# A change to a kernel

A Trainium2 kernel in raw Bass. Each change is traced through the code before it is run; then its result is given, and at the end why.

## The inputs

From the reference program:

~~~python
D_MODEL = 1024
BATCH = 1
SEQ = 512
DEPTH = 2
CHUNK = 64
N_HEADS_DN = 8
HEAD_DIM_DN = 128
KEY_WIDTH = N_HEADS_DN * HEAD_DIM_DN
SHORT_CONV = 4
CONV_CH = D_MODEL
DW_WIDTH = 31
D_FF = 2816
IN_COLS = 4 * KEY_WIDTH + 2 * N_HEADS_DN + 2 * CONV_CH + 2 * D_MODEL
EPS = 1e-6
kernel_name = 'hybrid_gdn_conformer_macaron_trunk'
_drawn_inputs = setup_inputs
def setup_inputs(seed: int = 0) -> dict:
    key = jax.random.key(seed)
    ks = jax.random.split(key, 24)
    def nrm(k, shape, scale):
        return jax.random.normal(k, shape, jnp.float32) * scale
    def gain(k, shape):
        return 1.0 + 0.02 * jax.random.normal(k, shape, jnp.float32)
    dt = jnp.exp(jax.random.uniform(ks[9], (DEPTH, N_HEADS_DN), jnp.float32,
                                    minval=float(np.log(1e-3)), maxval=float(np.log(1e-1))))
    return {
        'x': nrm(ks[0], (BATCH, SEQ, D_MODEL), 1.0),
        'ffn1_norm': gain(ks[1], (DEPTH, D_MODEL)),
        'ffn1_w_gate': nrm(ks[2], (DEPTH, D_MODEL, D_FF), D_MODEL ** -0.5),
        'ffn1_w_up': nrm(ks[3], (DEPTH, D_MODEL, D_FF), D_MODEL ** -0.5),
        'ffn1_w_down': nrm(ks[4], (DEPTH, D_FF, D_MODEL), D_FF ** -0.5),
        'mix_norm': gain(ks[5], (DEPTH, D_MODEL)),
        'w_in': nrm(ks[6], (DEPTH, D_MODEL, IN_COLS), D_MODEL ** -0.5),
        'qkv_conv_w': nrm(ks[7], (DEPTH, SHORT_CONV, 3 * KEY_WIDTH), SHORT_CONV ** -0.5),
        'a_log': jnp.log(jax.random.uniform(ks[8], (DEPTH, N_HEADS_DN), jnp.float32,
                                            minval=1.0, maxval=16.0)),
        'dt_bias': dt + jnp.log(-jnp.expm1(-dt)),
        'head_norm': gain(ks[10], (DEPTH, HEAD_DIM_DN)),
        'w_a_out': nrm(ks[11], (DEPTH, KEY_WIDTH, D_MODEL), KEY_WIDTH ** -0.5),
        'dw_conv_w': nrm(ks[12], (DEPTH, DW_WIDTH, CONV_CH), DW_WIDTH ** -0.5),
        'dw_conv_b': nrm(ks[13], (DEPTH, CONV_CH), 0.02),
        'conv_norm': gain(ks[14], (DEPTH, CONV_CH)),
        'w_b_out': nrm(ks[15], (DEPTH, CONV_CH, D_MODEL), CONV_CH ** -0.5),
        'w_o': nrm(ks[16], (DEPTH, D_MODEL, D_MODEL), D_MODEL ** -0.5),
        'ffn2_norm': gain(ks[17], (DEPTH, D_MODEL)),
        'ffn2_w_gate': nrm(ks[18], (DEPTH, D_MODEL, D_FF), D_MODEL ** -0.5),
        'ffn2_w_up': nrm(ks[19], (DEPTH, D_MODEL, D_FF), D_MODEL ** -0.5),
        'ffn2_w_down': nrm(ks[20], (DEPTH, D_FF, D_MODEL), D_FF ** -0.5),
        'final_norm': gain(ks[21], (D_MODEL,)),
    }
def setup_inputs(seed=0):
    import zlib
    import numpy as np
    out = dict(_drawn_inputs(seed))
    spreads = {}
    factors = {'ffn1_norm': 4.189,
     'mix_norm': 3.152,
     'head_norm': 24.451,
     'dw_conv_b': 11.435,
     'conv_norm': 36.358,
     'ffn2_norm': 15.62,
     'final_norm': 20.375}
    for name, (base, spread) in spreads.items():
        noise = np.random.default_rng([zlib.crc32(name.encode()), seed]).standard_normal(out[name].shape)
        drawn = base * np.exp(spread * noise) if base else spread * noise
        out[name] = __import__('jax').numpy.asarray(drawn.astype(out[name].dtype))
    for name, factor in factors.items():
        out[name] = (out[name] * factor).astype(out[name].dtype)
    return out
~~~

## The kernel

This version passes the check below. Parts that the changes do not touch are left out, as marked.

~~~python
from contextlib import ExitStack
import numpy as np
import concourse.bass as bass
from concourse import mybir
from concourse.alu_op_type import AluOpType as ALU
P = 128
DEPTH, SEQ, D, FF, HEADS = 2, 512, 1024, 2816, 8
KT = D // P
FT = FF // P
NC = SEQ // P
TAPS, SC = 31, 4
CONV = TAPS + 1
# ... lines 13 to 26 left out
I_ID, I_INCL, I_M1T, I_CAP, I_LV = 0, 1, 2, 3, 4
LEVELS = 6
N_CONST = I_LV + LEVELS
AB_V, AB_G = 15, 13
HS_G, HS_GC, HS_NEG, HS_BETA, HS_KD, HS_GL, HS_N = 0, 1, 2, 3, 4, 5, 6
# ... lines 32 to 40 left out
        self.sem, self.names, self.at, self.n = sem, names, {x: i + 1 for i, x in enumerate(names)}, 0
        assert len(self.at) == len(names)
    def step(self, name):
        assert self.names[self.n % len(self.names)] == name, (name, self.names[self.n % len(self.names)])
        self.n += 1
        return self.sem, 1
    def after(self, rnd, name):
        return (rnd + 1) * len(self.names) + self.at[name]
PE_ORDER = "H H gr kt H kk kq H so H H H x2t vt H H H xt0 y0 H H fb xy0".split()
for _l in range(1, LEVELS):
    PE_ORDER += ("H H H " if _l < LEVELS - 1 else "H H H H ").split() + f"xt{_l} y{_l} H H H xy{_l}".split()
PE_ORDER += "H H H xtf H H H vn0 H H os0".split()
for _c in range(1, NC):
    PE_ORDER += f"H H p{_c} H H vn{_c} H H H os{_c}".split()
# ... lines 55 to 61 stand in the diff
DVE_STEPS += ["vn0", "s0"]
# ... lines 63 to 69 stand in the diff
ACT_STEPS += ["XF", "XTF", "qsq"]
POOL_STEPS = ["qd", "rk"]
ACT_DENSE = ["q_raw", "q_tap", "k_raw", "k_tap", "v_raw", "v_tap", "g_th", "val", "gt_th"]
DVE_DENSE = ["dcol", "q1", "q2", "q3", "k1", "k2", "k3", "v1", "v2", "v3"]
def trunk(nc, x, params_in, ffn1_w_gate, ffn1_w_up, ffn1_w_down, w_in, w_ab, a_log, dt_bias, head_norm, w_a_out, w_b_out, w_o,
          ffn2_w_gate, ffn2_w_up, ffn2_w_down, consts, out):
    ds = bass.ds
    with ExitStack() as ctx:
        place = [(nc.sbuf_base + 63) // 64 * 64]
        def sb(name, shape, dt=F32):
            t = nc.alloc_sbuf_tensor_at(name, [P, *shape], dt, offset=place[0])
            place[0] += (4 * int(np.prod(shape)) + 63) // 64 * 64
            return t
        cst = sb("cst", [N_CONST, P])
        ident = cst[:, I_ID, :]
        incl = cst[:, I_INCL, :]
# ... lines 86 to 93 left out
        kd = sb("kd", [SEQ])
# ... lines 95 to 98 left out
        nrm = sb("nrm", [4, NC])
        pw = sb("pw", [2, NC])
# ... lines 101 to 113 left out
        o_hi = sb("o_hi", [HEADS, SEQ], F32R)
        o_lo = sb("o_lo", [HEADS, SEQ], F32R)
# ... lines 116 to 129 left out
        (qT, kT, dec, thv, attn, qd, NT, X, XT, Y) = (
            sb(n, [SEQ]) for n in "qT kT dec thv attn qd NT X XT Y".split())
        valb, gth, sgn, sgc, og = hf[0], hf[1], sqb[0], sqb[1], ssq
        S, R, VN = (sb(n, [P]) for n in ("S", "R", "VN"))
        hsc = sb("hsc", [HEADS, HS_N, NC])
        hs = sb("hs", [HS_N, NC])
        sm = sb("sm", [7, NC])
        ksum = sb("ksum", [NC])
# ... lines 138 to 141 left out
        ab = sb("ab", [NC, 16])
        abT = sb("abT", [SEQ])
        abw = sb("abw", [8, HEADS, NC])
        alb = sb("alb", [2, HEADS])
# ... lines 146 to 149 left out
        mg = sb("mg", [KT, SEQ])
        assert place[0] <= delta_at
        place[0] = delta_at
        c_lo = sb("c_lo", [KT, SEQ], F32R)
        cth = [sb(f"cth{i}", [SEQ]) for i in range(2)]
        assert max(place[0], ffn_end, dn_end) <= nc.sbuf_usable_end, (place[0], ffn_end, dn_end, nc.sbuf_usable_end)
        place[0] = c_at
        c_hi = sb("c_hi", [KT, SEQ], F32R)
        place[0] = arena
        mg_hi = sb("mg_hi", [KT, SEQ], F32R)
        mg_lo = sb("mg_lo", [KT, SEQ], F32R)
# ... lines 161 to 166 stand in the diff
        ident_in = sem("ident_in")
        x_in = [sem(f"x_in{k}") for k in range(KT)]
        half_hi = sem("half_hi")
        half_lo = sem("half_lo")
        init = sem("init")
        raw_landed = [sem(f"raw_landed{s}") for s in range(SLOTS)]
        hi_done = sem("hi_done")
        lo_v = sem("lo_v")
        neg_done = sem("neg_done")
        neg_seen = sem("neg_seen")
        lo_g = [sem(f"lo_g{s}") for s in range(SLOTS)]
        used = sem("used")
        x_upd = sem("x_upd")
        sq_done = sem("sq_done")
        ssq_done = sem("ssq_done")
        stat = sem("stat")
        var_done = sem("var_done")
        rs_done = sem("rs_done")
        bc = sem("bc")
# ... lines 186 to 191 stand in the diff
        hlo_v = sem("hlo_v")
        silu_done = sem("silu_done")
        gs_done = sem("gs_done")
        ub_done = sem("ub_done")
        hx_done = sem("hx_done")
        rinv_done = sem("rinv_done")
        prod_done = sem("prod_done")
        acthi_done = sem("acthi_done")
        actlo_done = sem("actlo_done")
        par_in = sem("par_in")
        par_done = sem("par_done")
# ... lines 203 to 236 left out
        pe_dn = Steps(sem("pe_dn"), PE_STEPS)
        ve_dn = Steps(sem("ve_dn"), DVE_STEPS)
        ac_dn = Steps(sem("ac_dn"), ACT_STEPS)
# ... lines 240 to 249 left out
        X_TILES = 8 + 24 * DEPTH
        def chunked(t):
            return t[:, :].rearrange("p (c i) -> p c i", c=NC)
        def each_chunk(i):
            return cst[:, i:i + 1, :].broadcast_to([P, NC, P])
# ... lines 255 to 260 left out
        NO = [(t, i) for t in (Y, dec, thv) for i in range(2)]
        def side(h):
            return slice(h * HALF, h * HALF + HALF)
        def whole(col):
            return col.broadcast_to([P, P])
        @block.sync
        def _(sp):
# ... lines 268 to 271 left out
            def unit(Rd, own, mine, c, src, kts=KT):
                if mine is not None:
                    if mine is lo_g:
# ... lines 275 to 279 left out
            def ffn_units(l, w_gate, w_up, w_down, r_f, v_f, r_d, v_d):
# ... lines 281 to 292 left out
                if first:
                    sp.dma_start(cst[:, 1:, :], consts[:, 1:, :]).then_inc(const_in, 16)
                if l < DEPTH - 1 and r_f == R_F2:
# ... lines 296 to 305 left out
            for l in range(DEPTH):
# ... lines 307 to 316 left out
                sp.dma_start(alb[:, 0, :], a_log[ds(l, 1), :].broadcast_to([P, HEADS])).then_inc(wab_in, 16)
                sp.dma_start(alb[:, 1, :], dt_bias[ds(l, 1), :].broadcast_to([P, HEADS])).then_inc(wab_in, 16)
# ... lines 319 to 343 left out
        def _(pe):
            def mm(o, a, b, start=True, stop=True, **kw):
                return nc.tensor.matmul(o, a, b, start=start, stop=stop, **kw)
            def three(bk, slot, kk, a_hi, a_lo, k, first, last, only=None):
                w = slice(kk * P, kk * P + P)
                r = None
                for j, (wt, at) in enumerate(((w_hi, a_hi), (w_hi, a_lo), (w_lo, a_hi))):
                    if only is None or only == j:
                        r = mm(bank[bk][:, :], wt[slot][:, w], at[:, k, :], start=first and j == 0, stop=last and j == 2)
                return r
            def norm_stats(rn, bk=6):
                pe.wait_ge(ssq_done, rn * 7 + 7)
                for c in range(NC):
                    m = mm(bank[bk][:, c:c + 1], ssq[:, c * P:c * P + P], ones[:, 0:1])
                m.then_inc(stat, 1)
            def norm_spread(nf, bk=7):
                pe.wait_ge(rs_done, nf + 1)
                for c in range(NC):
                    m = nc.tensor.transpose(bank[bk][:, c * P:c * P + P], whole(nrm[:, 1, c:c + 1]), ident)
                m.then_inc(bc, 1)
            def ffn(l, w, r_f, v_f, r_d, v_d, nrm_i, nf, base_upd):
# ... lines 365 to 391 left out
                end = w == 1 and l == DEPTH - 1
# ... lines 393 to 409 left out
                def seven_stats():
                    pe.wait_ge(ssq_done, 3 * DEPTH * 7 + 6)
# ... lines 412 to 416 left out
                def last_spread(h):
                    pe.wait_ge(fin_rs, h + 1)
                    for c in range(2 * h, 2 * h + 2):
                        m = nc.tensor.transpose(bank[2 + h][:, c * P:c * P + P], whole(nrm[:, 1, c:c + 1]), ident)
# ... lines 421 to 455 left out
            for n in (4, 4, 2, 2, 4):
                mm(bank[7][:, 0:n * P], ones[:, :], ones.rearrange("p (c i) -> p c i", c=1).broadcast_to([P, n, P]))
            pe.wait_ge(ident_in, 16)
            pe.wait_ge(init, 3)
            for l in range(DEPTH):
# ... lines 461 to 467 left out
                def ab_turn():
                    pe.wait_ge(ab_v, l * AB_V + 1)
                    for c in range(NC):
                        m = mm(bank[1][:, c * 16:c * 16 + 16], abT[0:16, c * P:c * P + P], cst[0:16, I_ID, 0:16])
# ... lines 472 to 477 left out
                def dense_half(s, Rg, c0, rd):
                    t, part = divmod(s, HALVES)
                    slot = (c0 + t) % SLOTS
                    if part == 0:
# ... lines 482 to 485 left out
                        if t < 2:
                            last = l * 8 + 7 if rd is None else rd - 1
                            pe.wait_ge(ac_ds.sem, ac_ds.after(last, ("val", "gt_th")[t]))
                        elif rd is None:
# ... lines 490 to 505 left out
                def each(o, a, b, name):
                    for c in range(NC):
                        m = mm(o[:, c * P:c * P + P], a[:, c * P:c * P + P], b[:, c * P:c * P + P])
                    m.then_inc(*pe_dn.step(name))
                def turn(o, a, name):
                    for c in range(NC):
                        m = nc.tensor.transpose(o[:, c * P:c * P + P], a[:, c * P:c * P + P], ident)
                    m.then_inc(*pe_dn.step(name))
                def stage(name, rn):
                    def ve(n, r=rn):
                        pe.wait_ge(ve_dn.sem, ve_dn.after(r, n))
                    def ac(n, r=rn):
                        pe.wait_ge(ac_dn.sem, ac_dn.after(r, n))
                    if name == "gr":
# ... lines 520 to 526 stand in the diff
                    elif name == "kk":
                        each(bank[2], kT, kT, name)
                    elif name == "kq":
                        ve("qT")
                        each(bank[3], kT, qT, name)
                    elif name == "vt":
                        ve("vT")
                        pe.wait_ge(ve_tl.sem, ve_tl.after(rn - 1, "og"))
                        turn(bank[4], va, name)
                    elif name == "x2t":
                        ve("x2T")
                        ac("eg")
                        for c in range(NC):
                            t = slice(c * P, c * P + P)
                            m = mm(bank[0][:, t], XT[:, t], ident, start=(c == 0), stop=(c == NC - 1), is_transpose=True)
                        m.then_inc(*pe_dn.step(name))
                    elif name[0] == "y":
                        lv = int(name[1:])
                        ac(f"n{lv}")
                        ac(f"XE{lv}")
# ... lines 547 to 549 left out
                        m.then_inc(*pe_dn.step(name))
                    elif name[:2] == "xy":
                        pass
                    elif name == "xtf":
                        ve("attnT")
                        ac("XF")
                        turn(bank[3], X, name)
                    elif name[:2] == "xt":
                        ac(f"XO{name[2:]}")
                        for q in range(2):
                            m = nc.tensor.transpose(bank[2][:, q * P:q * P + P], X[:, q * P:q * P + P], ident)
                        m.then_inc(*pe_dn.step(name))
                    elif name[:2] == "vn":
                        c = int(name[2:])
                        ac("vs")
                        if c:
                            ve(f"r{c}")
                        else:
                            ac("XTF")
                        mm(bank[1][:, 0:P], XT[:, c * P:c * P + P], (R[:, :] if c else vs[:, 0:P])).then_inc(*pe_dn.step(name))
                    elif name[:2] == "os":
                        c = int(name[2:])
                        t = slice(c * P, c * P + P)
                        ve(f"vn{c}")
                        pe.wait_ge(po_dn.sem, po_dn.after(rn, "qd"))
                        if c:
                            mm(bank[4][:, t], S[:, :], qd[:, t], stop=False)
                        m = mm(bank[4][:, t], VN[:, :], attn[:, t], start=(c == 0))
                        if c < NC - 1:
                            m = mm(bank[2][:, 0:P], kd[:, t], VN[:, :])
                        m.then_inc(*pe_dn.step(name))
                    elif name[0] == "p":
                        c = int(name[1:])
                        ve(f"s{c - 1}")
                        mm(bank[0][:, 0:P], kT[:, c * P:c * P + P], S[:, :]).then_inc(*pe_dn.step(name))
                def tail(name, rn):
                    if name == "so":
                        pe.wait_ge(po_tl.sem, po_tl.after(rn, "sum"))
                        pe.wait_ge(ve_tl.sem, ve_tl.after(rn - 1, "oF"))
                        for c in range(NC):
                            m = mm(bank[5][:, c:c + 1], attn[:, c * P:c * P + P], ones[:, 0:1])
                    else:
                        pe.wait_ge(po_tl.sem, po_tl.after(rn, "rs"))
                        for c in range(NC):
                            m = nc.tensor.transpose(bank[5][:, c * P:c * P + P], whole(sm[:, 5, c:c + 1]), ident)
                    m.then_inc(*pe_tl.step(name))
                def xy(lv, rn):
                    pe.wait_ge(ac_dn.sem, ac_dn.after(rn, f"XT{lv}"))
                    pe.wait_ge(ve_dn.sem, ve_dn.after(rn, f"yd{lv}"))
                    even = alternate(bank[0], lv, 0)
                    nb = P // (2 << lv)
                    for q in range(2):
                        m = mm(even[:, q * nb:q * nb + nb, :], XT[:, q * P:q * P + P], YD[:, q * P:q * P + P].rearrange("p (b s) -> p b s", s=2 << lv),
# ... lines 603 to 608 stand in the diff
                        stage(name, rn)
                def head(dense, rn, before=True):
                    s = 0
                    for name in PE_ORDER:
                        if name == "H":
                            dense_half(s, *dense)
                            s += 1
                            if rn is None:
                                if s == HALVES // 2 + 3:
                                    norm_stats(l * 3 + 1, 2)
                                elif s == HALVES + 3:
                                    norm_spread(l * 4 + 1, 3)
# ... lines 621 to 626 left out
                        elif rn is None:
# ... lines 628 to 642 left out
                for c in range(NC):
# ... lines 644 to 650 left out
                for m_ in range(PRE):
                    c = 2 * PRE + m_
                    first_unit(c)
                    for k in range(KT - 1):
                        if m_ == 0 and k == 4:
                            pe.wait_ge(gate_done, l * (2 * PRE) + 5)
                            pe.wait_ge(rs_done, l * 4 + 3)
                            for q in range(NC):
                                m = nc.tensor.transpose(bank[6][:, q * P:q * P + P], whole(nrm[:, 1, q:q + 1]), ident)
                            m.then_inc(bc, 1)
                        if m_ == 0 and k == 6:
                            pe.wait_ge(var_done, l * 4 + 3)
                            tail("so", last)
                        if m_ == 1 and k == 4:
                            tail("fb", last)
# ... lines 666 to 702 left out
        def _(act):
            def hi(Rd, c, residue=False):
                act.wait_ge(raw_landed[c % SLOTS], Rd * 16 + 16 * (c // SLOTS + 1))
                act.wait_ge(used, Rd * 4 + (c + 1))
                nc.scalar.activation(w_hi[c % SLOTS][:, :], raw[c % SLOTS][:, :], ACT.Copy).then_inc(hi_done, 1)
                if residue:
                    negative(c)
            def negative(c):
                nc.scalar.activation(w_lo[c % SLOTS][:, :], raw[c % SLOTS][:, :], ACT.Copy, scale=-1.0).then_inc(neg_done, 1)
# ... lines 712 to 717 left out
            def norm_hi(l, ks):
                for k in ks:
                    act.wait_ge(hf_done, l * 8 + (k + 1))
                    nc.scalar.activation(g_hi[:, k, :], hb[k % 4][:, :], ACT.Copy).then_inc(ghi_done, 1)
            def x_hi(k, row):
                nc.scalar.activation(h_hi[:, k, :], xT[:, k, :], ACT.Copy, scale=pcol[:, k, row:row + 1]).then_inc(hhi_done, 1)
            def ffn(l, w, r_f, r_d, nrm_i, upd0):
                end = w == 1 and l == DEPTH - 1
                def weigh(k, t):
                    nc.scalar.activation(xT[:, k, t], xT[:, k, t], ACT.Copy, scale=pcol[:, k, PR_FIN:PR_FIN + 1]).then_inc(fin_w, 1)
# ... lines 728 to 742 left out
                for i in range(2):
                    for c in range(12):
# ... lines 745 to 747 left out
                        if c % 3 == 2:
                            m = 4 * i + c // 3
                            if end and m == KT - 1:
                                act.wait_ge(ssq_done, 3 * DEPTH * 7 + 5)
# ... lines 752 to 768 left out
            act.dma_start(cst[:, 0:1, :], consts[:, 0:1, :]).then_inc(ident_in, 16)
# ... lines 770 to 776 left out
            def hi_halves(c):
                act.wait_ge(raw_landed[c], 16)
                act.wait_ge(used, c + 1)
                nc.scalar.activation(w_hi[c][:, 0:UNIT // 2], raw[c][:, 0:UNIT // 2], ACT.Copy).then_inc(half_hi, 1)
                nc.scalar.activation(w_hi[c][:, UNIT // 2:], raw[c][:, UNIT // 2:], ACT.Copy).then_inc(hi_done, 1)
            act.wait_ge(init, 3)
            nc.scalar.activation(nrm[:, 2:4, :], pw[:, :, :], ACT.Copy, scale=pw[:, 1, 0:1])
# ... lines 784 to 793 left out
            for l in range(DEPTH):
                ffn(l, 0, R_F1, R_D1, 0, 8)
                act.wait_ge(wab_in, l * 64 + 64)
                nc.scalar.activation(wab_hi[:, :, :], wab_raw[:, :, :], ACT.Copy).then_inc(abhi_done, 1)
                def ab_first():
                    act.wait_ge(ab_v, l * AB_V + 4)
                    nc.scalar.activation(abw[:, 1, :, :], abw[:, 1, :, :], ACT.Exp, scale=-1.0).then_inc(ab_a, 1)
                    nc.scalar.activation(abw[:, 5, :, :].rearrange("p h c -> p c h"), ab[:, :, 8:16], ACT.Tanh, scale=0.5).then_inc(ab_a, 1)
                def ab_exps():
                    act.wait_ge(ab_v, l * AB_V + AB_G + 1)
                    act.wait_ge(ab_pe, l * 3 + 3)
                    nc.scalar.activation(abw[:, 2, :, :], hsc[:, :, HS_GC, :], ACT.Exp).then_inc(ab_a, 1)
                    nc.scalar.activation(hsc[:, :, HS_KD, :], abw[:, 0, :, :], ACT.Exp).then_inc(ab_a, 1)
                    nc.scalar.activation(hsc[:, :, HS_GL, :], abw[:, 3, :, :], ACT.Exp).then_inc(ab_a, 1)
                def dense_steps(t, Rd, c0, rd):
# ... lines 809 to 816 left out
                    if rd is None:
                        if t == 0:
                            act.wait_ge(ve_dn.sem, ve_dn.after(l * 8 + 7, "vT"))
                            act.wait_ge(pe_dn.sem, pe_dn.after(l * 8 + 7, "vt"))
                        m = t // 2 + PRE * (t % 2)
                        nc.scalar.activation(mg[:, m, :], bk[:, :], ACT.Tanh, scale=0.5).then_inc(gate_done, 1)
                    elif t < 3:
                        n, dst, acc = (("q", q_raw, qa), ("k", k_raw, ka), ("v", v_raw, va))[t]
                        act.wait_ge(ve_ds.sem, ve_ds.after(rd - 1, f"{n}3"))
                        nc.scalar.activation(dst[:, SC - 1:], bk[:, :], ACT.Copy).then_inc(*ac_ds.step(f"{n}_raw"))
                        act.wait_ge(ve_dn.sem, ve_dn.after(rd - 1, f"{n}T"))
                        if n == "v":
                            act.wait_ge(pe_dn.sem, pe_dn.after(rd - 1, "vt"))
                        act.wait_ge(ve_ds.sem, ve_ds.after(rd, "dcol"))
                        w = PR_QKV + 3 * (SC - 1) + t
                        nc.scalar.activation(acc[:, :], bk[:, :], ACT.Copy, scale=dcol[:, w:w + 1]).then_inc(*ac_ds.step(f"{n}_tap"))
# ... lines 833 to 835 left out
                    elif t == 4:
                        act.wait_ge(ve_cr.sem, ve_cr.after(rd - 1, "craw"))
                        nc.scalar.activation(valb[:, :], bk[:, :], ACT.Copy).then_inc(*ac_ds.step("val"))
# ... lines 839 to 847 left out
                def first_head(dense):
# ... lines 849 to 854 left out
                    nc.scalar.activation(alb[:, 0, :], alb[:, 0, :], ACT.Exp).then_inc(ab_a, 1)
# ... lines 856 to 870 left out
                def silu_halves(rd):
                    act.wait_ge(pe_dn.sem, pe_dn.after(rd - 1, "xtf"))
                    act.wait_ge(ve_ds.sem, ve_ds.after(rd, "k3"))
                    nc.scalar.activation(Y[:, :], ka[:, :], ACT.Tanh).then_inc(*ac_dn.step("thk"))
                    nc.scalar.activation(X[:, :], qa[:, :], ACT.Tanh).then_inc(*ac_dn.step("thq"))
                def front(rn):
                    act.wait_ge(pe_dn.sem, pe_dn.after(rn - 1, "vn3"))
                    nc.scalar.activation(chunked(XT), each_chunk(I_ID), ACT.Copy).then_inc(*ac_dn.step("XTI"))
                    act.wait_ge(ve_ds.sem, ve_ds.after(rn, "v3"))
                    nc.scalar.activation(thv[:, :], va[:, :], ACT.Tanh).then_inc(*ac_dn.step("thv"))
                def head(dense, rn, held):
                    Rd, c0, rd = dense
                    gates = rd is None
                    def ve(n, r=rn):
                        act.wait_ge(ve_dn.sem, ve_dn.after(r, n))
                    def pe_(n, r=rn):
                        act.wait_ge(pe_dn.sem, pe_dn.after(r, n))
                    def halves(lv):
                        pe_(f"xy{lv - 1}" if lv else "x2t")
                        nc.scalar.activation(packed(X, 0, lv), alternate(bank[0], lv, 1), ACT.Copy).then_inc(*ac_dn.step(f"XO{lv}"))
                        nc.scalar.activation(packed(X, 1, lv), alternate(bank[0], lv, 0), ACT.Copy).then_inc(*ac_dn.step(f"XE{lv}"))
                    def turned(lv):
                        pe_(f"xt{lv}")
                        nc.scalar.activation(XT[:, 0:2 * P], bank[2][:, 0:2 * P], ACT.Copy).then_inc(*ac_dn.step(f"XT{lv}"))
                    def odd_columns(lv):
                        nc.scalar.activation(packed(*NO[lv], lv), alternate(NT, lv, 1), ACT.Copy).then_inc(*ac_dn.step(f"n{lv}"))
                    def squares(*ms):
# ... lines 898 to 913 stand in the diff
                    hi(*held)
                    halves(0)
                    negative(held[1])
                    turned(0)
                    ve("vT")
                    odd_columns(4)
                    act.wait_ge(ve_tl.sem, ve_tl.after(rn - 1, "og"))
                    act.wait_ge(ve_sg.sem, ve_sg.after(rn, "sg"))
                    nc.scalar.activation(sgc[:, :], sgn[:, :], ACT.Copy).then_inc(*ac_dn.step("sgc"))
                    halves(1)
                    turned(1)
                    dense_steps(0, *dense)
                    ve("attnT")
# ... lines 927 to 941 left out
                    pe_("vt")
                    act.wait_ge(ac_dn.sem, ac_dn.after(rn, "ksq"))
                    for c in range(NC):
                        a = nc.scalar.activation(vs[:, c * P:c * P + P], bank[4][:, c * P:c * P + P], ACT.Copy, scale=sm[:, 3, c:c + 1])
                    a.then_inc(*ac_dn.step("vs"))
# ... lines 947 to 951 left out
                    pe_(f"xy{LEVELS - 1}")
                    nc.scalar.activation(X[:, :], bank[0][:, :], ACT.Copy).then_inc(*ac_dn.step("XF"))
                    negative(c0 + 6)
                    pe_("xtf")
                    nc.scalar.activation(XT[:, :], bank[3][:, :], ACT.Copy).then_inc(*ac_dn.step("XTF"))
# ... lines 957 to 962 left out
                    nc.scalar.activation(NT[:, :], qT[:, :], ACT.Square, scale=float(np.sqrt(P * EPS))).then_inc(*ac_dn.step("qsq"))
# ... lines 964 to 968 left out
                    pe_("os3")
# ... lines 970 to 987 left out
                for k in range(KT):
# ... lines 989 to 991 left out
                    nc.scalar.activation(c_hi[:, k, :], hb[k % 4][:, :], ACT.Copy).then_inc(chi_done, 1)
# ... lines 993 to 995 left out
                def mg_round(k):
                    act.wait_ge(mg_done, l * 8 + (k + 2))
                    nc.scalar.activation(mg_hi[:, k, :], mg[:, k, :], ACT.Copy).then_inc(mghi_done, 1)
# ... lines 999 to 1023 left out
        def _(dve):
            tt, ts, stt = nc.vector.tensor_tensor, nc.vector.tensor_scalar, nc.vector.scalar_tensor_tensor
# ... lines 1026 to 1028 left out
            def norm_factor(nf, bk=6):
                dve.wait_ge(stat, nf + 1)
                ts(nrm[:, 0, :], bank[bk][:, 0:NC], 1.0 / D, EPS, ALU.mult, ALU.add).then_inc(var_done, 1)
            def norm_h(l, ks):
                for k in ks:
                    if k < KT:
                        if k >= 4:
                            dve.wait_ge((hlo_g, hlo_v)[k % 2], l * 4 + ((k - 4) // 2 + 1))
                        stt(out=hb[k % 4][:, :], in0=xT[:, k, :], scalar=pcol[:, k, PR_MIX:PR_MIX + 1], in1=ssq[:, :],
# ... lines 1038 to 1041 left out
            def add_x(m, Rd, c, upd, scale, bk):
                dve.wait_ge(used, Rd * 4 + (c + 1 + SLOTS))
                stt(out=xT[:, m, :], in0=bank[bk][:, :], scalar=scale, in1=xT[:, m, :], op0=ALU.mult, op1=ALU.add).then_inc(x_upd, 1)
            def x_rest(k, row, nh):
                dve.wait_ge(hhi_done, nh * 8 + (k + 1))
                stt(out=h_lo[:, k, :], in0=xT[:, k, :], scalar=pcol[:, k, row:row + 1], in1=h_hi[:, k, :].bitcast(F32),
# ... lines 1048 to 1054 left out
            def ffn(l, w, r_f, v_f, r_d, v_d, nrm_i, nf, row):
                end = w == 1 and l == DEPTH - 1
# ... lines 1057 to 1098 left out
                def last_add(h):
                    dve.wait_ge(fin_p, h + 1)
                    stt(out=xT[:, KT - 1, side(h)], in0=bank[5 + 2 * h][:, side(h)], scalar=0.5, in1=xT[:, KT - 1, side(h)],
# ... lines 1102 to 1105 left out
                def last_norm(h, a, b):
                    dve.wait_ge(fin_bc, h + 1)
                    dve.wait_ge(fin_w, KT - 1 + (h + 1 if b == KT else 0))
                    rs = bank[2 + h][:, side(h)].rearrange("p (k s) -> p k s", k=1).broadcast_to([P, b - a, HALF])
# ... lines 1110 to 1158 left out
            for l in range(DEPTH):
# ... lines 1160 to 1181 left out
                def conv_tap(rd, t, j):
# ... lines 1183 to 1188 left out
                    stt(out=acc[:, :], in0=src[:, j:j + SEQ], scalar=dcol[:, w:w + 1], in1=acc[:, :],
                        op0=ALU.mult, op1=ALU.add).then_inc(*ve_ds.step(f"{n_}{j + 1}"))
                def gate_product(rd):
                    dve.wait_ge(ac_ds.sem, ac_ds.after(rd, "g_th"))
                    dve.wait_ge(ac_dn.sem, ac_dn.after(rd - 1, "sgc"))
                    stt(out=sgn[:, :], in0=gth[:, :], scalar=1.0, in1=bank[7][:, :], op0=ALU.add, op1=ALU.mult).then_inc(*ve_sg.step("sg"))
# ... lines 1195 to 1212 left out
                ab_step(nc.vector.tensor_copy(ab[:, :, :], bank[1][:, 0:NC * 16].rearrange("p (c o) -> p c o", c=NC)))
                dtb = alb[:, 1, :].rearrange("p (h o) -> p h o", o=1).broadcast_to([P, HEADS, NC])
                z, e, sv, s2, po = (abw[:, i, :, :] for i in (0, 1, 2, 3, 4))
                ab_step(tt(z, ab[:, :, 0:8].rearrange("p c h -> p h c"), dtb, ALU.add))
                ab_step(stt(out=e, in0=z, scalar=-1.0, in1=z, op0=ALU.mult, op1=ALU.max))
# ... lines 1218 to 1237 left out
                dve.wait_ge(ab_h, l * 17 + hcount)
                tt(po, po, sv, ALU.mult).then_inc(ab_h, 1)
                dve.wait_ge(ab_h, l * 17 + hcount + 1)
                ab_step(ts(z, z, 0.0, None, ALU.max))
                ab_step(stt(out=z, in0=po, scalar=2.0, in1=z, op0=ALU.mult, op1=ALU.add))
                ea = alb[:, 0, :].rearrange("p (h o) -> p h o", o=1).broadcast_to([P, HEADS, NC])
                ab_step(tt(z, z, ea, ALU.mult))
                ab_step(ts(hsc[:, :, HS_BETA, :], abw[:, 5, :, :], 0.5, 0.5, ALU.mult, ALU.add))
                ab_step(ts(hsc[:, :, HS_G, :], z, -1.0, None, ALU.mult))
                assert n[0] == AB_G and hcount == 15
                def ab_sums():
# ... lines 1249 to 1254 stand in the diff
                def ab_decays():
                    dve.wait_ge(ab_a, l * 6 + 6)
                    ts(hsc[:, :, HS_NEG, :], abw[:, 2, :, :], -1.0, None, ALU.mult).then_inc(ab_v, 1)
                scale(4)
                conv_tap(l * 8, 2, 0)
                ab_sums()
                conv_tap(l * 8, 2, 1)
                conv_tap(l * 8, 2, 2)
                ab_decays()
                scale(5)
                def head(dense, hn, rn, before=True):
                    dn = rn is not None
                    end = CONV - LATE if dense else CONV
                    tap, late, summed = [0], [CONV - LATE], [1]
                    def long_tap(j, rn, hn):
# ... lines 1270 to 1275 left out
                        elif j < TAPS:
                            dve.wait_ge(taps, rn * CONV + (CONV + j - 1))
                            stt(out=acc[:, :], in0=src, scalar=ncol[:, j:j + 1], in1=acc[:, :], op0=ALU.mult, op1=ALU.add).then_inc(taps, 1)
# ... lines 1279 to 1297 left out
                    def conv_input():
                        if dn:
# ... lines 1300 to 1302 left out
                            stt(out=c_raw[:, TAPS - 1:], in0=gth[:, :], scalar=1.0, in1=valb[:, :], op0=ALU.add, op1=ALU.mult).then_inc(*ve_cr.step("craw"))
                    def ac(n, r=rn):
                        dve.wait_ge(ac_dn.sem, ac_dn.after(r, n))
                    def pe_(n, r=rn):
                        dve.wait_ge(pe_dn.sem, pe_dn.after(r, n))
                    def po_(n, r=rn):
                        dve.wait_ge(po_dn.sem, po_dn.after(r, n))
                    def me(n, r=rn):
                        dve.wait_ge(ve_dn.sem, ve_dn.after(r, n))
# ... lines 1312 to 1324 left out
                    def put(items):
                        for x in items:
# ... lines 1327 to 1338 left out
                            elif x == "a":
                                if dn:
                                    pe_("kq")
                                    tt(attn[:, :], dec[:, :], bank[3][:, :], ALU.mult).then_inc(*ve_dn.step("attnT"))
                            else:
                                conv(*x)
                    def level(lv):
                        if dn:
                            pe_(f"y{lv}")
                            tt(YD[:, :].rearrange("p (q c) -> p q c", q=2), bank[1][:, 0:2 * P].rearrange("p (q c) -> p q c", q=2),
                               cst[:, I_LV + lv:I_LV + lv + 1, :].broadcast_to([P, 2, P]), ALU.mult).then_inc(*ve_dn.step(f"yd{lv}"))
                        put(behind[lv])
                        if not dense and lv == 4:
                            c_sum()
                    if dn:
                        me("vn3", rn - 1)
                        dve.wait_ge(ab_v, (l + 1) * AB_V)
                        ts(hs[:, :, :], hsc[:, hn, :, :], 1.0, None, ALU.mult).then_inc(*ve_dn.step("hs"))
                        def act_of(n, src, dst, th):
                            ac(f"th{n}")
                            stt(out=dst[:, :], in0=th[:, :], scalar=1.0, in1=src[:, :], op0=ALU.add, op1=ALU.mult).then_inc(*ve_dn.step(f"{n}T"))
                        act_of("k", ka, kT, Y)
# ... lines 1361 to 1369 stand in the diff
                            tail("og", rn - 1)
                        ac("ksq")
                        ts(sm[:, 0, :], ksum[:, :], EPS, None, ALU.add).then_inc(*ve_dn.step("skE"))
                        me("skE")
                        nc.vector.reciprocal(sm[:, 1, :], sm[:, 0, :]).then_inc(*ve_dn.step("rden"))
                        me("rden")
                        tt(sm[:, 2, :], sm[:, 1, :], hs[:, HS_BETA, :], ALU.mult).then_inc(*ve_dn.step("bnk2"))
                        me("bnk2")
                        ts(sm[:, 6, :], sm[:, 2, :], -1.0, None, ALU.mult).then_inc(*ve_dn.step("neg"))
                        me("neg")
                        ac("decT")
                        pe_("kk")
                        if before:
                            dve.wait_ge(po_tl.sem, po_tl.after(rn - 1, "sum"))
                        for c in range(NC):
                            t = slice(c * P, c * P + P)
                            a = stt(out=NT[:, t], in0=bank[2][:, t], scalar=sm[:, 6, c:c + 1], in1=dec[:, t], op0=ALU.mult, op1=ALU.mult)
                        a.then_inc(*ve_dn.step("NT"))
                        me("NT")
                        ac("XTI")
# ... lines 1390 to 1393 left out
                        act_of("v", va, va, thv)
# ... lines 1395 to 1402 left out
                    else:
                        for c in range(NC):
                            t = slice(c * P, c * P + P)
                            if c:
                                pe_(f"p{c}")
                                stt(out=R[:, :], in0=bank[0][:, 0:P], scalar=hs[:, HS_NEG, c:c + 1], in1=vs[:, t],
                                    op0=ALU.mult, op1=ALU.add).then_inc(*ve_dn.step(f"r{c}"))
                                put("t" if dense or c == 1 else "s")
                            pe_(f"vn{c}")
                            ts(VN[:, :], bank[1][:, 0:P], sm[:, 2, c:c + 1], None, ALU.mult).then_inc(*ve_dn.step(f"vn{c}"))
                            put(("tt", "gt", "tt", "")[c])
# ... lines 1414 to 1419 stand in the diff
                                    stt(out=S[:, :], in0=S[:, :], scalar=hs[:, HS_GL, c:c + 1], in1=bank[2][:, 0:P],
                                        op0=ALU.mult, op1=ALU.add).then_inc(*ve_dn.step(f"s{c}"))
                                put("t" if dense else "s")
                        fill(CONV)
                        if not dense:
                            c_sum()
                def tail(name, rn, hn=None):
                    if name == "og":
                        dve.wait_ge(ac_tl.sem, ac_tl.after(rn, "osq"))
                        a = stt(out=og[:, :], in0=bank[4][:, :], scalar=hnh[:, 0:1], in1=sgc[:, :], op0=ALU.mult, op1=ALU.mult)
                    elif name == "vE":
                        dve.wait_ge(pe_tl.sem, pe_tl.after(rn, "so"))
                        a = ts(sm[:, 4, :], bank[5][:, 0:NC], P * EPS * EPS, None, ALU.add)
                    elif name == "oF":
                        dve.wait_ge(pe_tl.sem, pe_tl.after(rn, "fb"))
# ... lines 1435 to 1450 left out
                def c_norm(k):
                    if k >= 4:
                        dve.wait_ge(clo_v, l * 8 + (k - 3))
                    stt(out=hb[k % 4][:, :], in0=c_all[:, k, :], scalar=pcol[:, k, PR_CN:PR_CN + 1], in1=bank[6][:, :],
                        op0=ALU.mult, op1=ALU.mult).then_inc(cn_done, 1)
                def c_silu(k):
                    dve.wait_ge(cth_done, l * 8 + (k + 1))
                    stt(out=hb[k % 4][:, :], in0=cth[k % 2][:, :], scalar=1.0, in1=hb[k % 4][:, :], op0=ALU.add, op1=ALU.mult).then_inc(cp_done, 1)
# ... lines 1459 to 1461 left out
                def gated(n):
                    dve.wait_ge(used, Rt * 4 + (2 * PRE + n + 1 + SLOTS))
                    dve.wait_ge(gate_done, (l + 1) * (2 * PRE))
                    stt(out=mg[:, n, :], in0=mg[:, n, :], scalar=1.0, in1=bank[n][:, :], op0=ALU.add, op1=ALU.mult).then_inc(t_done, 1)
                dve.wait_ge(stat, l * 4 + 3)
                ts(nrm[:, 0, :], bank[5][:, 8:8 + NC], 1.0 / D, EPS, ALU.mult, ALU.add).then_inc(var_done, 1)
# ... lines 1468 to 1497 left out
                def gates(m, last=False):
                    Rd = l * R_LAYER + m + (R_T + 3)
                    n = l * (2 * N) + m * 2
                    for c in range(4):
# ... lines 1502 to 1504 left out
                        if c >= 2:
# ... lines 1506 to 1508 left out
                            stt(out=(t0, t1)[c - 2][:, :], in0=(thA, thB)[c - 2][:, :], scalar=1.0, in1=bank[c][:, :],
# ... lines 1510 to 1527 left out
        def _(pool):
# ... lines 1529 to 1532 left out
            for st in (pe_dn, ve_dn, ac_dn, po_dn, pe_tl, ve_tl, ac_tl, po_tl, ac_ds, ve_ds, ve_sg, ve_cr):
# ... lines 1534 to 1538 left out
            def sum_squares(done, sums, n, base, ms=None):
                for m in ms or range(1, n + 1):
                    pool.wait_ge(done, base * 8 + (m + 1))
                    if m > 1:
                        pool.wait_ge(sums, base * n + (m - 1))
                    tt(ssq[:, :], ssq[:, :], sqb[m % 2][:, :], ALU.add).then_inc(sums, 1)
# ... lines 1545 to 1548 left out
                pool.wait_ge(ghi_done, l * 8 + (k + 1))
                tt(g_lo[:, k, :], hb[k % 4][:, :], g_hi[:, k, :].bitcast(F32), ALU.subtract).then_inc(hlo_g, 1)
            pool.wait_ge(init, 3)
            for l in range(DEPTH):
                inverse_root(l * 4)
                Rh = l * R_LAYER + R_H
                sum_squares(sq_done, ssq_done, KT - 1, l * 3 + 1)
                inverse_root(l * 4 + 1)
                def head(Rd, G, c0, rn, before=True):
                    def ac(n):
                        pool.wait_ge(ac_dn.sem, ac_dn.after(rn, n))
                    def ve(n):
# ... lines 1561 to 1567 stand in the diff
                        tt(qd[:, :], qd[:, :], qT[:, :], ALU.mult).then_inc(*po_dn.step("qd"))
                        if before:
                            mean_root(rn - 1)
                        tt(sm[:, 3, :], sm[:, 0, :], pw[:, 1, :], ALU.pow).then_inc(*po_dn.step("rk"))
                        lo(Rd, G, c0 + 3)
                    for t in range(4):
                        if rn is None and t < 2:
# ... lines 1575 to 1580 stand in the diff
                    tt(attn[:, :], attn[:, :], NT[:, :], ALU.add).then_inc(*po_tl.step("sum"))
                def mean_root(rn):
                    pool.wait_ge(ve_tl.sem, ve_tl.after(rn, "vE"))
                    tt(sm[:, 5, :], sm[:, 4, :], pw[:, 0, :], ALU.pow).then_inc(*po_tl.step("rs"))
                Gh = l * G_LAYER - 1
                head(Rh, Gh, 0, None)
                lo(Rh, Gh, 8)
                head(Rh, Gh, 6, l * 8, before=False)
                lo(Rh, Gh, 14)
                for p in range(3):
                    for half in range(2):
                        head(Rh + p * 3 + 3, Gh + p * 3 + 3, 6 * half, l * 8 + p * 2 + (1 + half))
# ... lines 1593 to 1600 left out
                sum_squares(sq_done, ssq_done, KT - 1, l * 3 + 3, range(1, KT - (l == DEPTH - 1)))
# ... lines 1602 to 1610 left out
def laid_out(inputs):
    a = {name: np.asarray(v) for name, v in inputs.items()}
    cols = [a["dw_conv_w"].transpose(0, 2, 1), a["dw_conv_b"], a["conv_norm"], a["ffn1_norm"], a["mix_norm"], a["ffn2_norm"],
            a["qkv_conv_w"].reshape(DEPTH, SC, 3, D).transpose(0, 3, 1, 2).reshape(DEPTH, D, 3 * SC),
            np.stack([a["final_norm"]] * DEPTH)]
    cols = np.concatenate([c if c.ndim == 3 else c[:, :, None] for c in cols], axis=2)
    a["params_in"] = cols.reshape(DEPTH, KT, P, PR_N).transpose(0, 2, 1, 3)
    a["x"] = a["x"][0].T.reshape(KT, P, SEQ)
    w = a["w_in"]
    a["w_ab"] = w[:, :, C_AB:C_AB + N_AB].reshape(DEPTH, KT, P, N_AB).transpose(0, 2, 1, 3).reshape(DEPTH, P, KT * N_AB)
# ... lines 1621 to 1625 left out
def kernel(**inputs):
# ... lines 1627 to 1630 left out
    for name, a in laid_out(inputs).items():
        arrays[f"in_{name}"] = a
        args.append(nc.dram_tensor(f"in_{name}", a.shape, mybir.dt.from_np(a.dtype), kind="ExternalInput").ap())
    out = nc.dram_tensor("out_x", (KT, P, SEQ), F32, kind="ExternalOutput").ap()
# ... lines 1635 to 1637 left out
~~~

## The check

Each version is built for the chip and then run in the instruction-level simulator with its race detector on. The run must end, and the outputs must be finite and agree with the reference within bounds. A version can fail by a data race, a semaphore race, a deadlock, NaN or inf, wrong values, a read of memory that it has not written, or a refusal by the build. The simulator fills memory that was never written with NaN and refuses most reads of bytes that still belong to an earlier tile.

## Change 1, to the kernel above

~~~diff
--- before.py
+++ after.py
@@ -55,7 +55,7 @@
 HALVES = 12
 LATE = 8
 assert PE_ORDER.count("H") == 6 * HALVES, PE_ORDER.count("H")
-PE_STEPS = [x for x in PE_ORDER if x not in ("H", "so", "fb")]
+PE_STEPS = [x for x in PE_ORDER if x not in ("H", "gr", "so", "fb")]
 PE_TAIL = ["so", "fb"]
 DVE_STEPS = ["hs", "kT", "qT", "dmin", "skE", "rden", "bnk2", "neg", "NT", "x2T", "vT", "yd0", "attnT"]
 DVE_STEPS += [f"yd{_l}" for _l in range(1, LEVELS)]
@@ -63,7 +63,7 @@
 for _c in range(1, NC):
     DVE_STEPS += [f"r{_c}", f"vn{_c}"] + ([f"s{_c}"] if _c < NC - 1 else [])
 DVE_TAIL = ["og", "vE", "oF", "ohi", "olo"]
-ACT_STEPS = ["thk", "thq", "XTI", "thv", "ksq", "eg", "decT", "kd", "n0", "n1"]
+ACT_STEPS = ["thk", "thq", "XTI", "thv", "eg", "ksq", "decT", "kd", "n0", "n1"]
 ACT_AFTER = [["n4", "sgc"], ["n2"], ["n3"], ["n5"], ["vs"], []]
 for _l in range(LEVELS):
     ACT_STEPS += [f"XO{_l}", f"XE{_l}", f"XT{_l}"] + ACT_AFTER[_l]
@@ -161,6 +161,7 @@
         thA, thB, t0, t1 = hf[0], hf[1], sqb[0], sqb[1]
         csum, csq = hf[1], (hf[0], sqb[0])
         bank = [ctx.enter_context(nc.psum_tensor(f"bank{i}", [P, SEQ], F32)) for i in range(8)]
+        gc_rows = nc.dram_tensor("gc_rows", (DEPTH, HEADS * NC, P), F32, kind="Internal").ap()
         def sem(name):
             return ctx.enter_context(nc.semaphore(name))
         const_in = sem("const_in")
@@ -186,6 +187,11 @@
         hf_done = sem("hf_done")
         hhi_done = sem("hhi_done")
         ghi_done = sem("ghi_done")
+        gr_done = sem("gr_done")
+        gct_pe = sem("gct_pe")
+        gct_a = sem("gct_a")
+        gct_out = sem("gct_out")
+        row_in = sem("row_in")
         mrinv_done = sem("mrinv_done")
         scaled = sem("scaled")
         hlo_g = sem("hlo_g")
@@ -520,7 +526,8 @@
                         ve("hs")
                         for c in range(NC):
                             m = nc.tensor.transpose(bank[0][:, c * P:c * P + P], whole(hs[:, HS_GC, c:c + 1]), ident)
-                        m.then_inc(*pe_dn.step(name))
+                        m.then_inc(gr_done, 1)
+                        nc.tensor.transpose(bank[5][0:HEADS * NC, 0:P], abw[:, 4, :, :].rearrange("p h c -> p (h c)"), ident).then_inc(gct_pe, 1)
                     elif name == "kt":
                         ve("kT")
                         turn(bank[1], kT, name)
@@ -603,6 +610,8 @@
                                start=False, stop=True, skip_group_check=True)
                     m.then_inc(*pe_dn.step(f"xy{lv}"))
                 def run_stage(name, rn):
+                    if name == "gr" and rn != l * 8:
+                        return
                     if name.startswith("xy"):
                         xy(int(name[2:]), rn)
                     else:
@@ -898,16 +907,24 @@
                         if gates:
                             for m in ms:
                                 c_square(m)
+                    if rn == l * 8:
+                        act.wait_ge(gr_done, l + 1)
+                        nc.scalar.activation(qd[:, :], bank[0][:, :], ACT.Exp).then_inc(*ac_dn.step("eg"))
+                    else:
+                        act.wait_ge(row_in, (rn - l) * 16)
+                        nc.scalar.activation(qd[:, :], dec[:, :], ACT.Exp).then_inc(*ac_dn.step("eg"))
                     pe_("kt")
                     for c in range(NC):
                         a = nc.scalar.activation(vs[:, c * P:c * P + P], bank[1][:, c * P:c * P + P], ACT.Square, accum_out=ksum[:, c:c + 1])
                     a.then_inc(*ac_dn.step("ksq"))
                     ve("dmin")
-                    nc.scalar.activation(qd[:, :], bank[0][:, :], ACT.Exp).then_inc(*ac_dn.step("eg"))
                     nc.scalar.activation(dec[:, :], dec[:, :], ACT.Exp).then_inc(*ac_dn.step("decT"))
                     for c in range(NC):
                         a = nc.scalar.activation(kd[:, c * P:c * P + P], bank[1][:, c * P:c * P + P], ACT.Copy, scale=hs[:, HS_KD, c:c + 1])
                     a.then_inc(*ac_dn.step("kd"))
+                    if rn == l * 8:
+                        act.wait_ge(gct_pe, l + 1)
+                        nc.scalar.activation(S[0:HEADS * NC, :], bank[5][0:HEADS * NC, 0:P], ACT.Copy).then_inc(gct_a, 1)
                     ve("NT")
                     odd_columns(0)
                     odd_columns(1)
@@ -1249,6 +1266,7 @@
                     dve.wait_ge(ab_pe, l * 3 + 3)
                     sums = bank[1][:, 0:64].rearrange("p (s h c) -> p s h c", s=2, h=HEADS)
                     nc.vector.tensor_copy(hsc[:, :, HS_GC, :], sums[:, 0])
+                    nc.vector.tensor_copy(abw[:, 4, :, :], sums[:, 0])
                     nc.vector.tensor_copy(abw[:, 3, :, :], sums[:, 1]).then_inc(ab_h, 1)
                     dve.wait_ge(ab_h, l * 17 + 17)
                     tt(abw[:, 0, :, :], abw[:, 3, :, :], hsc[:, :, HS_GC, :], ALU.subtract).then_inc(ab_v, 1)
@@ -1361,9 +1379,13 @@
                         act_of("q", qa, qT, X)
                         late_tap()
                         late_tap()
-                        pe_("gr")
+                        if rn == l * 8:
+                            dve.wait_ge(gr_done, l + 1)
+                        else:
+                            ac("eg")
+                        me("hs")
                         for c in range(NC):
-                            a = stt(out=dec[:, c * P:c * P + P], in0=bank[0][:, c * P:c * P + P], scalar=hs[:, HS_GC, c:c + 1], in1=cst[:, I_CAP, :],
+                            a = stt(out=dec[:, c * P:c * P + P], in0=(bank[0] if rn == l * 8 else dec)[:, c * P:c * P + P], scalar=hs[:, HS_GC, c:c + 1], in1=cst[:, I_CAP, :],
                                     op0=ALU.subtract, op1=ALU.min)
                         a.then_inc(*ve_dn.step("dmin"))
                         if before:
@@ -1414,6 +1436,8 @@
                             if c < NC - 1:
                                 pe_(f"os{c}")
                                 if c == 0:
+                                    if rn == l * 8:
+                                        dve.wait_ge(gct_out, (l + 1) * 16)
                                     ts(S[:, :], bank[2][:, 0:P], 1.0, None, ALU.mult).then_inc(*ve_dn.step("s0"))
                                 else:
                                     me(f"s{c - 1}")
@@ -1561,7 +1585,7 @@
                         pool.wait_ge(ve_dn.sem, ve_dn.after(rn, n))
                     if rn is not None:
                         if before:
-                            pool.wait_ge(pe_dn.sem, pe_dn.after(rn, "gr"))
+                            ve("kT")
                             square_sum(rn - 1)
                         ac("eg")
                         ve("neg")
@@ -1575,6 +1599,15 @@
                             h_rest(l, 4 * t)
                             h_rest(l, 4 * t + 2)
                         lo(Rd, G, c0 + t + 4)
+                        if t == 0 and rn is not None and rn != l * 8 + 7:
+                            if rn == l * 8:
+                                pool.wait_ge(gct_a, l + 1)
+                                pool.dma_start(out=gc_rows[l], in_=S[0:HEADS * NC, :]).then_inc(gct_out, 16)
+                                pool.wait_ge(gct_out, (l + 1) * 16)
+                            pool.wait_ge(pe_dn.sem, pe_dn.after(rn, "y3"))
+                            h = rn + 1 - l * 8
+                            row = gc_rows[l, h * NC:h * NC + NC, :].rearrange("(o c) i -> o (c i)", o=1)
+                            pool.dma_start(out=dec[:, :], in_=row.broadcast_to([P, SEQ])).then_inc(row_in, 16)
                 def square_sum(rn):
                     pool.wait_ge(ac_dn.sem, ac_dn.after(rn, "qsq"))
                     pool.wait_ge(ac_tl.sem, ac_tl.after(rn, "osq"))
~~~

### Trace

**Step 1. Inventory.**
- `PE_STEPS` loses "gr".
- `ACT_STEPS` moves "eg" before "ksq".
- `gc_rows` is new DRAM, (2, 32, 128) F32. Semaphores `gr_done`, `gct_pe`, `gct_a`, `gct_out`, `row_in` are new.
- PE "gr" writes bank[0], increments `gr_done`, then transposes `abw[:, 4]` into bank[5][0:32, 0:128]. `run_stage` skips it unless rn == l*8.
- ACT: the exp into `qd` comes before the `kt` wait and reads bank[0] or `dec`. At rn == l*8 ACT copies bank[5] to S[0:32].
- DVE `ab_sums` also writes `abw[:, 4]`. `dmin` reads `dec` in place for later heads. `s0` gains a `gct_out` wait.
- Pool: the "gr" wait becomes `ve("kT")`. At t == 0 it stores S to `gc_rows` and loads a broadcast row into `dec`.

**Step 2. Step counts.** Does the sequence of increments still match the names? "gr" no longer calls `pe_dn.step`, and it is absent from `PE_STEPS`. In ACT the calls now run thk, thq, XTI, thv, eg, ksq, decT, kd, which is the list's order. Both visible uses of the name "gr" in waits are replaced. An unseen one would be a lookup error, and the printed lines show none.

**Step 3. Source of the rows.** `tensor_copy(abw[:, 4, :, :], sums[:, 0])` has no increment of its own. The next DVE copy increments `ab_h`; the Trainium skill's page on the PSUM buffer calls the VectorE queue strict FIFO. The following DVE step waits for `ab_h`, and `ab_v` reaches (l+1)*AB_V only after it. `hs` waits for that value and PE gr waits for `hs`. The older content, `po`, was last read in `stt(out=z, in0=po, ...)`, an earlier step in the chain. So PE sees gc at column h*4+c. Input [128, 32] gives output [32, 128], with row h*4+c holding chunk c of head h. Shapes and fp32 output are legal.

**Step 4. Bank 5.** Could another engine be using it? Delta work uses banks 0 to 4. The dense units alternate between two banks, as the waits `("val", "gt_th")[t]` show, and the gate product reads bank[7]. Earlier FFN reads by `add_x` precede `hs` on DVE. The next visible writer is PE `so` for rn = l*8, run in head l*8+1. It waits for Pool "sum" of l*8. Pool reaches that only after head l*8, where it waited `gct_a`. The ACT read is therefore complete before the overwrite.

**Step 5. S as staging.** In layer 1, rn = 8, the old S was last read by PE os3 of head 7. `gct_pe` is incremented by a later PE instruction, and matmuls complete in program order, so ACT's write follows. The store reads S after `gct_a`. DVE overwrites S at `s0` after `gct_out` >= (l+1)*16: 16 for l = 0, 32 for l = 1. One full DMA increment is required each time. No PE read of S falls between, since p1 waits for s0 and os0 does not use S.

**Step 6. DRAM round trip.** Does the load see the stored rows? Pool waits for `gct_out` at the full count before issuing the load, as the Trainium skill's DMA page requires of dependent DMAs. Later heads inherit this through Pool's own order. For rn = 0, h = 1 gives rows 4:8; for rn = 3, h = 4 gives 16:20; for rn = 6, h = 7 gives 28:32. The row [4,128] becomes [1,512], broadcast to [128,512], equal to what four transposes of broadcast columns produced. The values agree provided DVE's `hn` is rn - l*8; the calls setting it are left out.

**Step 7. `dec` free at the load.** Readers in head rn: NT, then attnT on DVE, after which `NO[2]` and `NO[3]` put n2 and n3 in `dec`. These are read by PE y2 and y3; n4 and n5 go to `thv`. ACT takes odd columns 2 and 3 after `ve("attnT")`, so attnT's read precedes them. Pool waits for y3, which waits for n3. All old accesses close. In the next head the first user is the ACT exp after `row_in`; DVE `dmin` waits `ac("eg")`, ordering both its read of the DMA data and its in-place write behind the ACT read.

**Step 8. `row_in` thresholds.** Layer 0 issues seven loads, rn 0 to 6. Head 1 waits 16, head 4 waits 64, head 7 waits 112. In layer 1 head 8 uses bank[0]; head 9 waits (9-1)*16 = 128, the eighth load; head 15 waits 224, the fourteenth. The load of head rn needs y3(rn), which follows eg(rn), so only one is in flight.

**Step 9. `qd` overwritten earlier.** Formerly the exp followed `pe_("kt")`, hence PE os3 of the previous head. `row_in` implies only y3 of that head. Is os3 still covered? `pe_("os3")` stands at the end of the ACT head rn-1, so the same sequencer has passed it before head rn. At rn == l*8, `gr_done` comes from a PE instruction after the previous os3.

**Step 10. Bank 0, hs and Pool's wait.** For later heads bank[0] is next written at x2t, after DVE `x2T`, behind R3. At l*8 x2t also waits eg and, through x2T, dmin. PE kt waits kT, later than `hs` and `vn3`. Pool's `square_sum` still waits `qsq` and `osq` before touching attn; kT implies hs, as gr did. DVE kT needs `thk`, not Pool's sum, so no cycle.

**Step 11. Deadlock through y3.** Pool stalls at t = 0 having done lo for c0+3 and c0+4. H's before y3: 12 in the opening, 6 for level 1, 6 for level 2, 3 for level 3, total 27. At twelve per unit PE is in unit c0+2, whose lo exists. Unit c0+5 begins at half 60, well after. At rn = l*8, `gct_a` needs PE gr and ACT kd, both before NT and independent of s0; DVE's s0 wait cannot hold y3, which precedes it. The raw-slot waits are partly left out; with four slots, units up to c0+6 need at most the residue of c0+2.

**Step 12. Weighing.** No fault was followed to a failure. The riskiest new access is the DMA into `dec` while the head still runs, closed by `pool.wait_ge(pe_dn.sem, pe_dn.after(rn, "y3"))` and, on the reading side, `act.wait_ge(row_in, (rn - l) * 16)`. Remaining doubt lies in omitted slot waits and the `hn` calls. The forecast is a pass.

Verdict before the run: it passes the check (chance of passing: 84 in 100).

### Result

The version failed with a data race.

~~~text
PsumBankConflict: PSUM bank conflict (core 0): DVE READ(bank0) and the earlier Activation READ(bank0) both use PSUM bank 0, partitions 0-31, and nothing orders them: the earlier instruction is Activation instruction #170 and engine DVE is only synchronized with Activation instructions through #165.
Prior Instruction I-10568 : ACT Activation wait:S[gr_done]>=1 out=[dt.float32@qd_101_set:[[512, 128], [1, 512]]] in=[dt.float32@bank0_set:[[512, 128], [1, 512]], 0, 1, 0] func=ActivationFunctionType.Exp  update:S[ac_dn]++1
Current Instruction I-14032 : DVE TensorScalarPtr wait:S[ve_dn]>=29 out=[dt.float32@dec_98_set:[[512, 128], [1, 128]]] in=[dt.float32@bank0_set:[[512, 128], [1, 128]], dt.float32@hs_110_set+4:[[24, 128], [1, 1]], dt.float32@cst_49_set+384:[[1280, 128], [1, 128]]] op0=AluOpType.subtract reverse0=False op1=AluOpType.min reverse1=False apply_transpose=False is_tensor_scalar_addr=False is_scalar_tensor_tensor=True is_tensor_tensor_scan=False negate_second_output=False 
Prior Instruction Traceback:
  File
~~~

## Trying a fix

The message sets DVE's read of `bank0`, the `stt` that writes `dec` after `S[ve_dn]>=29`, against ACT's `Exp` read of `bank0`, which waits for `S[gr_done]>=1`. `DVE_STEPS` has 28 names, so 29 is "hs" of head 0. DVE has seen ACT only through #165; the exp is #170. The traceback is cut. Before the change ACT's exp followed `ve("dmin")`. Change 1 moved it ahead of that wait, and at `rn == l * 8` both engines now wait only for `gr_done`. Two engines may not read one PSUM bank and quadrant unordered. While both stay on `bank0`, a repair must order the two reads. `ac("eg")` on DVE does so, already serves the other heads, and implies `gr_done`; delaying ACT for dmin would undo the earlier exp. Layer 1's head 8 shares the line.

~~~diff
--- before.py
+++ after.py
@@ -1380,8 +1380,5 @@
                         late_tap()
                         late_tap()
-                        if rn == l * 8:
-                            dve.wait_ge(gr_done, l + 1)
-                        else:
-                            ac("eg")
+                        ac("eg")
                         me("hs")
                         for c in range(NC):
~~~

DVE now reads bank 0 only after ACT's exp has completed, and that exp follows PE's transposes through `gr_done`. PE's next write of the bank waits for eg and x2T, so it follows both reads. No count changes. A cycle is unlikely, because the exp needs PE gr, which needs only `hs` from this DVE head, and `thv` needs taps issued before it. The remaining risk is a second fault behind the first, in the bank 5 staging or the DMA into `dec`. Chance of passing: 80 in 100.

The patched version passed the check.

The run confirms that one wait on `eg` orders the two bank 0 reads; the patched version was not run on a chip. The patch cures the fault with no more order than needed: in the first head of each layer DVE's `dmin` can no longer start beside ACT's exp. All of the change's DMA rows and the early exp stay. Mending the wait on ACT would also order the pair, but would give up the early exp in that head.

## Why change 1 failed

The deciding rule is in the message and in the Trainium skill's PSUM page: two different engines on one bank and 32-partition quadrant must be ordered, and reads against reads count. Before the change `ve("dmin")` stood in front of the exp and protected this pair. That page measured ScalarE-read with VectorE-read raising `PSUM_COLLISION` with wrong data, so a chip would be harmed whenever the two reads overlap.

The trace in hindsight. Step 10 went wrong. It asked who next writes bank[0] ("x2t also waits eg and, through x2T, dmin") and never paired its two readers, as if two reads could not conflict. Step 9 missed the clue: it says "Formerly the exp followed `pe_("kt")`", but the moved line also stood after `ve("dmin")`. Step 7 cites `ac("eg")` correctly for the later heads that it treats, but the failing version has that wait only in the `else` branch, and no step checked the `rn == l * 8` branch for a wait between the two reads.

Step 12 then ranked the DMA into `dec` as riskiest, with that pair absent. Recounting steps 8 and 11 gives the same numbers: thresholds 16, 64, 112, 128 and 224, and 27 H's before `y3`. The trace named no second fault, and the passing run of the patched version showed none.

To carry over. When an instruction that touches PSUM is moved above a wait, list every engine's access to the same bank and 32-partition quadrants, reads included, and find the wait or chain of waits that orders each cross-engine pair in each branch.
